# Transformer layers with several attention kinds, dense feed-forward blocks and experts

A Trainium2 kernel in Tile, and a series of changes to it. Each change is traced through the code, then its result is given.

The kernel runs 256 tokens of width 1024 through normalised attention branches, gated merges, feed-forward blocks and an expert layer, with the residual kept in `res`. `Stream` loads weights through rings of SBUF slots and splits them into a high and a low part, and `mm3` forms three tensor-engine products per pair into PSUM banks taken by `pa` and `pb`. The scalar and vector engines evacuate those banks, and `evac_split` writes a result back as a high and a low part. Work that can wait is put in `soon` and `beside`, and `tick` traces it between matmul groups. Recorded dependences between tiles order the engines, while `joined` fixes the scalar and vector order where one phase ends and the next begins.

## The inputs

The reference program's inputs, by name, type and shape:

~~~text
x: float32 [1, 256, 1024]
mem: float32 [1, 256, 1024]
g_mix: float32 [1, 1024]
w_in: float32 [1, 1024, 6664]
b_forget: float32 [1, 8]
g_q_moba: float32 [1, 64]
g_k_moba: float32 [1, 64]
g_q_fox: float32 [1, 64]
g_k_fox: float32 [1, 64]
g_q_mem: float32 [1, 128]
g_k_mem: float32 [1, 128]
g_mem: float32 [1, 1024]
w_mem_kv: float32 [1, 1024, 1024]
w_br_moba: float32 [1, 512, 1024]
w_br_fox: float32 [1, 512, 1024]
w_br_mem: float32 [1, 512, 1024]
w_out: float32 [1, 1024, 1024]
g_ffn: float32 [1, 1024]
w_gate: float32 [1, 1024, 2816]
w_up: float32 [1, 1024, 2816]
w_down: float32 [1, 2816, 1024]
hg_w_in_2: float32 [1024, 4096]
hg_lb_2: float32 [3, 1024]
hg_norm_g_2: float32 [128]
hg_w_out_2: float32 [1024, 1024]
da_w_in_2: float32 [1024, 3072]
da_lam_2: float32 [4, 64]
da_norm_g_2: float32 [128]
da_w_out_2: float32 [1024, 1024]
nsa_w_in_2: float32 [1024, 2584]
nsa_cmp_pe_2: float32 [2, 32, 128]
nsa_cmp_w1_2: float32 [2, 4096, 128]
nsa_cmp_w2_2: float32 [2, 128, 128]
nsa_w_out_2: float32 [1024, 1024]
sb_w_in_2: float32 [1024, 3072]
sb_w_out_2: float32 [1024, 1024]
ffn_w_gate_2: float32 [1, 1024, 2816]
ffn_w_up_2: float32 [1, 1024, 2816]
ffn_w_down_2: float32 [1, 2816, 1024]
moe_w_router_2: float32 [1, 1024, 8]
moe_w_gate_2: float32 [1, 8, 1024, 3584]
moe_w_up_2: float32 [1, 8, 1024, 3584]
moe_w_down_2: float32 [1, 8, 3584, 1024]
ln_g_2: float32 [2, 2, 1024]
ln_b_2: float32 [2, 2, 1024]
~~~

## The kernel

This version passes the check below. Parts that the changes do not touch are left out, as marked.

~~~python
import math
from contextlib import ExitStack
import numpy as np
import concourse.bass as bass
import concourse.tile as tile
from concourse import mybir
from concourse._compat import with_exitstack
F32 = mybir.dt.float32
F32R = mybir.dt.float32r
BF16 = mybir.dt.bfloat16
U32 = mybir.dt.uint32
I32 = mybir.dt.int32
AF = mybir.ActivationFunctionType
ALU = mybir.AluOpType
AX = mybir.AxisListType
PSUM = bass.MemoryType.PSUM
D = 1024
S = 256
KD = D // 128
DFF = 2816
NE = 8
DFE = 3584
NCH = DFE // 512
NEG = -1e30
RAW, HI, LO, LAG = 2, 4, 4, 2
FINE = 4
PRIO, PIECES, PM = 400, 2, 2
QK, ROPE, AVD, AVH = 1, 0, 1, 2
LAM_INIT = 0.8 - 0.6 * math.exp(-0.3 * 1)
ALPHA = 4.0 ** 0.25
MS = {mybir.EngineType.Activation, mybir.EngineType.DVE}
LOGEXP = "natural_log_exp_and_others"
C_ID, C_ONES, C_MISC, C_KEEP = 0, 128, 256, 288
C_F1, C_COSM, C_SINM, C_CAUS, C_F1E = 288, 288, 304, 320, 448
C_HM, C_HME = 448, 768
C_DA, C_COSD, C_SIND, C_DAE = 768, 768, 832, 896
C_RT, C_STRI, C_IOTA, C_N = 896, 896, 1024, 1152
P_QM, P_KM, P_QF, P_KF, P_QC, P_KC, P_HN, P_DN, P_BF, P_LAM, P_LB, P_RG, P_N = 0, 1, 2, 3, 4, 5, 6, 7, 8, 9, 13, 37, 69
def constants():
    c = np.zeros((128, C_N), np.float32)
    p = np.arange(128)
    pos = np.arange(S, dtype=np.float32)
    c[p, C_ID + p] = 1.0
    c[:, C_ONES:C_ONES + 128] = 1.0
    inv_m = (1.0 / (np.float32(500000.0) ** (np.arange(8, dtype=np.float32) * np.float32(2.0) / np.float32(16)))).astype(np.float32)
    inv_d = (np.float32(10000.0) ** (-np.arange(32, dtype=np.float32) / np.float32(32))).astype(np.float32)
    ang_m = (pos[None, :] * inv_m[:, None]).astype(np.float32)
    ang_d = (pos[None, :] * inv_d[:, None]).astype(np.float32)
    for t in range(2):
        tk = slice(t * 128, t * 128 + 128)
        c[:, C_COSM + 8 * t:C_COSM + 8 * t + 8] = np.cos(ang_m[:, tk]).T
        c[:, C_SINM + 8 * t:C_SINM + 8 * t + 8] = np.sin(ang_m[:, tk]).T
        c[:, C_COSD + 32 * t:C_COSD + 32 * t + 32] = np.cos(ang_d[:, tk]).T
        c[:, C_SIND + 32 * t:C_SIND + 32 * t + 32] = np.sin(ang_d[:, tk]).T
    c[:, C_STRI:C_STRI + 128] = (p[:, None] < p[None, :])
    c[:, C_IOTA:C_IOTA + 128] = p[None, :]
    c[:, C_CAUS:C_CAUS + 128] = np.where(p[None, :] <= p[:, None], 0.0, NEG)
    for i, b in enumerate((32, 16, 8, 4, 2)):
        t = p[p % b >= b // 2]
        c[:, C_HM + 64 * i:C_HM + 64 * (i + 1)] = (p[:, None] // b == t[None, :] // b) & (p[:, None] % b < b // 2)
    m = C_MISC
    for r in (0, 64):
        c[r + 8:r + 16, m] = 1.0
        c[r:r + 8, m + 1] = -1.0
        for h in range(8):
            c[r + h, m + 2 + h] = 1.0
            c[r + 8 + h, m + 10 + h] = 1.0
    c[:, m + 18] = p % 64 < 16
    c[:, m + 19] = p % 64 >= 16
    c[:, m + 20:m + 28] = np.arange(8)[None, :]
    return c
def params(i):
    t = np.zeros((128, P_N), np.float32)
    for col, name in ((P_QM, "g_q_moba"), (P_KM, "g_k_moba"), (P_QF, "g_q_fox"), (P_KF, "g_k_fox")):
        t[0:64, col] = i[name][0]
        t[64:128, col] = i[name][0]
    t[:, P_QC] = i["g_q_mem"][0]
    t[:, P_KC] = i["g_k_mem"][0]
    t[:, P_HN] = i["hg_norm_g_2"]
    t[:, P_DN] = i["da_norm_g_2"]
    t[0:80, P_BF] = np.tile(i["b_forget"][0], 10)
    t[0:64, P_LAM:P_LAM + 4] = i["da_lam_2"].T
    t[:, P_LB:P_LB + 24] = i["hg_lb_2"].reshape(3, 8, 128).transpose(2, 0, 1).reshape(128, 24)
    t[:, P_RG:P_RG + 16] = i["g_q_moba"][0][0:16]
# ... lines 85 to 88 left out
    def cols8(w, c0, n):
        out.extend((w, None, 0, 8, c, 256) for c in range(c0, c0 + n, 256))
    def cols4(w, c0, n, rows=D):
        out.extend((w, None, k, 4, c, 512) for c in range(c0, c0 + n, 512) for k in range(0, rows, 512))
    def rows2(w, r0=0, n=D):
        out.extend((w, None, k, 2, 0, D) for k in range(r0, r0 + n, 256))
    def ffn(g, u, d):
        for f in range(0, DFF, 256):
            cols8(g, f, 256)
            cols8(u, f, 256)
            if f:
                rows2(d, f - 256, 256)
        rows2(d, DFF - 256, 256)
# ... lines 102 to 136 left out
class Stream:
# ... lines 138 to 144 left out
    def drop(self, pool):
        r = self.rings["r"]
        i = self.turn["r"] % len(r)
        self.rings["r"], self.turn["r"] = [p for p in r[i:] + r[:i] if p is not pool], 0
    def seek(self, i):
        self.n_load = self.n_split = self.n_use = i
    def grow(self, kind, more):
        self.turn[kind] = len(self.rings[kind])
        self.rings[kind] = self.rings[kind] + list(more)
    def _tile(self, kind, dtype):
# ... lines 155 to 157 left out
        return p.tile([128, 2048], dtype, tag="w" + kind, name="w" + kind, bufs=ring.count(p))
# ... lines 159 to 175 left out
    def ahead(self, n):
        while self.n_split < min(len(self.kinds), self.n_use + n):
            self._split()
    def get(self, ahead=None):
        self.ahead(len(self.rings["h"]) if ahead is None else ahead + 1)
        k = self.kinds[self.n_use][3]
        h, l = self.parts.pop(self.n_use)
        self.n_use += 1
        return (h.rearrange("p (k c) -> p k c", k=k), l.rearrange("p (k c) -> p k c", k=k))
@with_exitstack
def tile_kernel(ctx: ExitStack, tc: tile.TileContext, cst, par, wst, x, mem, g_mix, g_mem, g_ffn, w_forget,
                moe_w_router, ln_g, ln_b, out):
    nc = tc.nc
    V, A, T = nc.vector, nc.scalar, nc.tensor
    kinds, first_expert = plan()
    pool = lambda name, bufs=1, **k: ctx.enter_context(tc.tile_pool(name=name, bufs=bufs, **k))
    const = pool("const")
    wp = pool("wp")
    W = Stream(nc, wst, kinds, [wp] * RAW, [wp] * HI, [wp] * LO)
# ... lines 195 to 199 left out
    def pa(name="pa"):
        return psA.tile([128, 512], F32, tag="A", name=name)
    def pb(name="pb"):
        return psB.tile([128, 512], F32, tag="B", name=name)
    def half(ps):
        return ps.rearrange("p (b t) -> p b t", b=2)
    c1 = ctx.enter_context(ExitStack())
    f1 = c1.enter_context(tc.tile_pool(name="f1", bufs=1))
    cs = const.tile([128, C_KEEP], F32, name="cs")
    pr = const.tile([128, P_N], F32, name="pr")
    res = const.tile([128, 2, D], F32, name="res")
    identb = const.tile([128, 128], BF16, name="identb")
    causb = const.tile([128, 128], BF16, name="causb")
    cf = f1.tile([128, C_F1E - C_F1], F32, name="cf")
    memt = f1.tile([128, 2, D], F32, tag="mg", name="memt")
    wf = f1.tile([128, KD, 8], F32, name="wf")
    def bcast(sp, row):
        t = sp.tile([128, D], F32, tag="gb", name="gb", bufs=2)
        nc.sync.dma_start(out=t, in_=row.partition_broadcast(128))
        return t
    def bcast2(t, l, j):
        for c, row in enumerate((ln_g, ln_b)):
            nc.sync.dma_start(out=t[:, c * D:c * D + D], in_=row[l, j].partition_broadcast(128))
        return t[:, 0:D], t[:, D:2 * D]
    A.preload_act_table_set(LOGEXP)
    warm = f1.tile([128, 128], BF16, name="warm")
# ... lines 226 to 238 left out
    def logexp_after(ins):
        with tc.issue_after(ins.ins):
            A.preload_act_table_set(LOGEXP)
    def rstd_begin(ms, scale, eps):
        v, r = (sm.tile([128, 1], F32, tag=n, name=n, bufs=4) for n in ("nv", "nr"))
# ... lines 244 to 247 left out
    def rstd_end(v, r):
        w = sm.tile([128, 1], F32, tag="nw", name="nw", bufs=4)
# ... lines 250 to 253 left out
    def inv_sqrt(m, eps, between):
        v, r, w = (mo.tile([128, 2], F32, name=n) for n in ("iv", "ir", "iw"))
        i = mo.tile([128, 2], I32, name="ii")
# ... lines 257 to 268 left out
    def urgent():
        return tc.high_priority(offset=PRIO)
    def evac_split(hi, lo, ps):
        A.activation(out=hi, in_=ps, func=AF.Copy)
        V.tensor_tensor(lo, ps, hi.bitcast(F32), op=ALU.subtract)
    def new_x():
        return (act.tile([128, KD, S], F32R, tag="xh", name="xh"), act.tile([128, KD, S], F32R, tag="xl", name="xl"))
    def to_fm(X, src, t, c, bank):
        ps = bank("tp").rearrange("p (k c) -> p k c", k=4)
        for k in range(4):
            T.transpose(ps[:, k], src[:, k * 128:k * 128 + 128], ident)
        r, tk = slice(4 * c, 4 * c + 4), slice(t * 128, t * 128 + 128)
        return lambda: evac_split(X[0][:, r, tk], X[1][:, r, tk], ps)
    def mm3(ps, pairs, first=True, last=True, late=1, mid=None):
        n = len(pairs)
        for i, ((ah, al), (bh, bl)) in enumerate(pairs):
            T.matmul(ps, ah, bh, start=first and i == 0, stop=False)
            if late:
                T.matmul(ps, al, bh, start=False, stop=False)
            else:
                T.matmul(ps, ah, bl, start=False, stop=False)
        if mid is not None:
            mid()
        for i, ((ah, al), (bh, bl)) in enumerate(pairs):
            if late:
                T.matmul(ps, ah, bl, start=False, stop=last and i == n - 1)
            else:
                T.matmul(ps, al, bh, start=False, stop=last and i == n - 1)
    def rms_t(X, src, gb, t, bank, n2):
        st = sm.tile([128, 1], F32, tag="rst", name="rst")
# ... lines 299 to 305 left out
        def turned():
            for c in range(2):
                to_fm(X, n[:, c * 512:c * 512 + 512], t, c, bank)()
        return turned
    beside, soon, ready = [], [], []
    def later(fn, ticks, holds=True):
        soon.append([ticks, fn, holds])
    def tick():
        for s in soon:
            s[0] -= 1
        while soon and soon[0][0] < 0:
            soon.pop(0)[1]()
        while beside and not any(s[2] for s in soon):
            if callable(beside[0]):
                beside.pop(0)()
                return
            if next(beside[0], "end") != "end":
                return
            beside.pop(0)
    def finished():
        while soon or beside:
            tick()
        ready.clear()
    def fm_unit(X, nk=8, cols=256, mid=None):
        wh, wl = W.get()
        outs = []
        for c2 in range(0, cols, 256):
            ps = half(pa("fm"))
            for b in range(2):
                c = slice(c2 + b * 128, c2 + b * 128 + 128)
                mm3(ps[:, b], [((wh[:, k, c], wl[:, k, c]), (X[0][:, k], X[1][:, k])) for k in range(nk)],
                    late=0, mid=mid)
                if nk == 8 or b:
                    tick()
            outs.append(ps)
        return outs
    def tok_cols(X, ahead=None):
        w = [W.get(ahead), W.get(ahead)]
        for t in range(2):
            tk = slice(t * 128, t * 128 + 128)
            ps = pa("tk")
            mm3(ps, [((X[0][:, k, tk], X[1][:, k, tk]), (w[k // 4][0][:, k % 4], w[k // 4][1][:, k % 4]))
                     for k in range(KD)], mid=tick)
            tick()
            yield t, ps
    def rows_acc(y, w, accs, t, first, last, cols=(0, 1)):
        tk = slice(t * 128, t * 128 + 128)
        for c in cols:
            cc = slice(c * 512, c * 512 + 512)
            mm3(accs[2 * t + c], [((y[0][:, k, tk], y[1][:, k, tk]), (w[0][:, k, cc], w[1][:, k, cc]))
                                  for k in range(2)], first, last)
    def blocks2(Y, u):
        return Y[0][:, 2 * u:2 * u + 2], Y[1][:, 2 * u:2 * u + 2]
    def out_proj(Y, accs, after=None):
        for u in range(2):
            w = W.get()
            while (soon or beside) and u not in ready:
                tick()
            for t in range(2):
                rows_acc(blocks2(Y, u), w, accs, t, u == 0, False)
                tick()
            if after is not None:
                after(u)
        w = [W.get(), W.get(2)]
        def tail(t):
            for c in range(2):
                for u in (2, 3):
                    rows_acc(blocks2(Y, u), w[u - 2], accs, t, False, u == 3, (c,))
        return tail
    def joined(tail, finish, start, between=None, early=False):
        with tc.manual_schedule(engines=MS):
            tail(0)
            finish(0)
            tail(1)
            if between is not None:
                between()
            if early:
                later(lambda: finish(1), 0)
            rest0 = start(0)
            if not early:
                finish(1)
            W.ahead(1)
            rest1 = start(1)
            W.ahead(2)
            rest0()
            rest1()
    def ffn_begin(X, ff):
        U = (ff.tile([128, 2, S], F32R, tag="uh", name="uh"), ff.tile([128, 2, S], F32R, tag="ul", name="ul"))
        w = []
        def start(t):
            if t == 0:
                w.extend((W.get(0), W.get(0)))
            tk = slice(t * 128, t * 128 + 128)
            ps = half(pa("gu"))
            for i in range(2):
                mm3(ps[:, i], [((X[0][:, k, tk], X[1][:, k, tk]), (w[i][0][:, k], w[i][1][:, k]))
                               for k in range(KD)])
            def rest():
                sg = ff.tile([128, 2, S], F32, tag="sg", name="sg")
                A.activation(out=sg[:, 0], in_=ps[:, 0], func=AF.Silu)
                V.tensor_tensor(sg[:, 0], sg[:, 0], ps[:, 1], op=ALU.mult)
                tp = pb("tp").rearrange("p (k c) -> p k c", k=4)
                for k in range(2):
                    T.transpose(tp[:, k], sg[:, 0, k * 128:k * 128 + 128], ident)
                evac_split(U[0][:, :, tk], U[1][:, :, tk], tp[:, 0:2])
            return rest
        return start, U
    def ffn(X, U, accs, ff):
        prev = U
        for f in range(256, DFF, 256):
            U = (ff.tile([128, 2, S], F32R, tag="uh", name="uh"), ff.tile([128, 2, S], F32R, tag="ul", name="ul"))
            (pg,) = fm_unit(X)
            sg = ff.tile([128, 2, S], F32, tag="sg", name="sg")
            last_silu = A.activation(out=sg, in_=pg, func=AF.Silu)
            (pu,) = fm_unit(X)
            V.tensor_tensor(sg, sg, pu, op=ALU.mult)
            evac_split(U[0], U[1], sg)
            if f < DFF - 256:
                w = W.get()
                for t in range(2):
                    rows_acc(prev, w, accs, t, f == 256, False)
                prev = U
        logexp_after(last_silu)
        w = [W.get(), W.get(2)]
        def tail(t):
            for c in range(2):
                for y, wd, e in ((prev, w[0], False), (U, w[1], True)):
                    rows_acc(y, wd, accs, t, False, e, (c,))
        return tail
    Xm, X = new_x(), new_x()
    vc = f1.tile([128, 2, 512], F32, name="v", tag="v", bufs=2)
# ... lines 437 to 445 left out
    n2 = f1.tile([128, 2, D], F32, tag="th", name="nrm", bufs=1)
# ... lines 447 to 454 left out
    gq = f1.tile([128, 6], F32, name="gq")
    V.tensor_copy(gq, pr[:, 0:6])
    for c in (P_QM, P_KM):
        V.tensor_scalar(out=gq[:, c:c + 1], in0=gq[:, c:c + 1], scalar1=plain, scalar2=rot, op0=ALU.mult, op1=ALU.add)
    for c, f in ((P_QM, 0.125), (P_QF, 0.125), (P_QC, 128.0 ** -0.5)):
        V.tensor_scalar(out=gq[:, c:c + 1], in0=gq[:, c:c + 1], scalar1=f, scalar2=None, op0=ALU.mult)
    rc = f1.tile([128, 2, 2, 2, 8], F32, name="rc")
    rs = f1.tile([128, 2, 2, 2, 8], F32, name="rs")
    for j in range(2):
        g = pr[:, P_RG + 16 * j:P_RG + 16 * j + 16].rearrange("p (e i) -> p e i", e=2)
        for t in range(2):
            co, si = (cf[:, c - C_F1 + 8 * t:c - C_F1 + 8 * t + 8] for c in (C_COSM, C_SINM))
            V.tensor_tensor(rc[:, j, t], g, co[:, None, :].to_broadcast([128, 2, 8]), op=ALU.mult)
            V.scalar_tensor_tensor(out=rs[:, j, t, 0], in0=g[:, 1], scalar=-1.0, in1=si, op0=ALU.mult, op1=ALU.mult)
            V.tensor_tensor(rs[:, j, t, 1], g[:, 0], si, op=ALU.mult)
    wfh = f1.tile([128, KD, 10, 8], F32R, name="wfh")
    wfl = f1.tile([128, KD, 10, 8], F32R, name="wfl")
    evac_split(wfh, wfl, wf[:, :, None].to_broadcast([128, KD, 10, 8]))
    def row_norms(ps, n, eps, tables=True):
        H = 512 // n
        vw = lambda a: a.rearrange("p (h d) -> p h d", h=H)
        sq = sm.tile([128, 512], F32, tag="sq", name="sq", bufs=2)
        with urgent():
            A.activation(out=sq, in_=ps, func=AF.Square)
            m, r, w = (sm.tile([128, 8], F32, tag=f"q{i}", name=f"q{i}", bufs=2)[:, 0:H] for i in range(3))
            V.tensor_reduce(out=m, in_=vw(sq), axis=AX.X, op=ALU.add)
            V.tensor_scalar(out=m, in0=m, scalar1=1.0 / n, scalar2=eps, op0=ALU.mult, op1=ALU.add)
            if tables:
                A.activation(out=r, in_=m, func=AF.Ln)
                A.activation(out=r, in_=r, func=AF.Exp, scale=-0.5)
            else:
                i = r.bitcast(I32)
                V.tensor_scalar(out=i, in0=m.bitcast(I32), scalar1=1, scalar2=None, op0=ALU.logical_shift_right)
                V.tensor_scalar(out=i, in0=i, scalar1=-1.0, scalar2=float(0x5f3759df), op0=ALU.mult, op1=ALU.add)
            for _ in range(1 if tables else 3):
                V.tensor_tensor(w, r, r, op=ALU.mult)
                V.scalar_tensor_tensor(out=w, in0=w, scalar=-0.5, in1=m, op0=ALU.mult, op1=ALU.mult)
                V.scalar_tensor_tensor(out=r, in0=w, scalar=1.5, in1=r, op0=ALU.add, op1=ALU.mult)
            V.tensor_tensor(vw(sq), vw(ps), r[:, :, None].to_broadcast([128, H, n]), op=ALU.mult)
        return sq
    def turned4(src):
        tp = pb("tp").rearrange("p (k c) -> p k c", k=4)
        for k in range(4):
            T.transpose(tp[:, k], src[:, k * 128:k * 128 + 128], ident)
        return tp
    def qk_norm(X, gcol, n, between=None):
        dst = f1.tile([128, 4, S], F32, name="qk", tag="qk", bufs=4)
        for t, ps in tok_cols(X):
            d = row_norms(ps, n, 1e-6)
            if gcol in (P_QM, P_KM):
                j = gcol - P_QM
                x = d.rearrange("p (h d) -> p h d", h=8)[:, :, 0:16].rearrange("p h (e i) -> p h e i", e=2)
                a, b = (f1.tile([128, 8, 2, 8], F32, tag=f"ro{i}", name=f"ro{i}", bufs=1) for i in range(2))
                V.tensor_tensor(a, x, rc[:, j, t][:, None].to_broadcast([128, 8, 2, 8]), op=ALU.mult)
                for e in range(2):
                    V.tensor_tensor(b[:, :, e], x[:, :, 1 - e], rs[:, j, t, e][:, None].to_broadcast([128, 8, 8]),
                                    op=ALU.mult)
                V.tensor_tensor(x, a, b, op=ALU.add)
            def rest(t=t, d=d):
                A.activation(out=dst[:, :, t * 128:t * 128 + 128], in_=turned4(d), func=AF.Copy,
                             scale=gq[:, gcol:gcol + 1])
            later(rest, QK)
            if between is not None:
                between(t)
        return dst
    def val(X):
        v = f1.tile([128, 2, 512], F32, name="v", tag="v", bufs=2)
        for t, ps in tok_cols(X):
            A.activation(out=v[:, t], in_=ps, func=AF.Copy)
        return v
    def scores(sp, q, k, causal, bias=None, bufs=3, bank=None):
        n0 = 128 if causal else S
        ps = (bank or pb)("sc")[:, 0:n0 + S]
        P = sp.tile([128, 512], F32, name="P", tag="P", bufs=bufs)[:, 0:n0 + S]
        nmx = sm.tile([128, 2], F32, tag="nmx", name="nmx", bufs=4)
        sums = sm.tile([128, 2], F32, tag="sums", name="sums", bufs=4)
# ... lines 531 to 543 left out
    def attention(Y, nh, dh, q, k, v, causal, bias=None):
        hb = 128 // dh
        n0 = 128 if causal else S
        halves = ((0, slice(0, n0)), (1, slice(n0, n0 + S)))
        P, pt, yp = {}, {}, None
        def begin(h):
            P[h], rs = scores(f1, q(h), k(h), causal, bias(h) if bias is not None else None, bufs=3, bank=pa)
            for t, c in halves:
                V.tensor_scalar(out=P[h][:, c], in0=P[h][:, c], scalar1=rs[:, t:t + 1], scalar2=None, op0=ALU.mult)
        def turn(h):
            p = P.pop(h)
            pT = pb("pT").rearrange("p (c t) -> p c t", c=4)
            T.transpose(pT[:, 0], p[:, 0:128], ident)
            T.transpose(pT[:, 1], p[:, n0:n0 + 128], ident)
            T.transpose(pT[:, 2], p[:, n0 + 128:n0 + 256], ident)
            if not causal:
                T.transpose(pT[:, 3], p[:, 128:256], ident)
            pt[h] = f1.tile([128, 4, 128], F32, tag="pt", name="pt", bufs=2)
            n = 3 if causal else 4
            A.activation(out=pt[h][:, 0:n], in_=pT[:, 0:n], func=AF.Copy)
        def weigh(h, yp):
            r = h % (2 * hb)
            o = yp[(h % hb) * dh:(h % hb) * dh + dh, r // hb]
            hv = slice(h * dh, h * dh + dh)
            p = pt.pop(h)
            T.matmul(o, v[:, 0, hv], p[:, 0:2], start=True, stop=False)
            T.matmul(o[:, 128:256], v[:, 1, hv], p[:, 2], start=False, stop=causal)
            if not causal:
                T.matmul(o[:, 0:128], v[:, 1, hv], p[:, 3], start=False, stop=True)
            if r == 2 * hb - 1:
                b2 = h // hb - 1
                evac_split(Y[0][:, b2:b2 + 2], Y[1][:, b2:b2 + 2], yp)
        def step(i):
            nonlocal yp
            h = i - LAG - 1
            if h >= 0:
                if h % (2 * hb) == 0:
                    yp = half(pb("yp"))
                weigh(h, yp)
            if 0 <= i - LAG < nh:
                turn(i - LAG)
            if i < nh:
                begin(i)
        beside.extend(lambda i=i: step(i) for i in range(nh + LAG + 1))
    def pair(t):
        return lambda h: t[64 * (h % 2):64 * (h % 2) + 64, h // 2]
    n2 = f1.tile([128, 2, D], F32, tag="th", name="nrm", bufs=1)
    turned = [rms_t(X, res, gb_mix, t, pa, n2) for t in range(2)]
    kc = qk_norm(Xm, P_KC, 128, lambda t: turned[t]())
    qc = qk_norm(X, P_QC, 128)
    yc = new_x()
    attention(yc, 4, 128, lambda h: qc[:, h], lambda h: kc[:, h], vc, False)
    qm = qk_norm(X, P_QM, 64)
    km = qk_norm(X, P_KM, 64)
    vm = val(X)
    finished()
    ym = tuple(f1.tile([128, 4, S], F32R, name="ym", tag="gb", bufs=2) for _ in range(2))
    attention(ym, 8, 64, pair(qm), pair(km), vm, True)
    mg = f1.tile([128, KD, S], F32, name="mg", tag="mg")
    def branch(Y, first=False):
        th = f1.tile([128, KD, S], F32, name="th", tag="th", bufs=1)
        for u in range(4):
            (ps,) = fm_unit(X)
            A.activation(out=th[:, 2 * u:2 * u + 2], in_=ps, func=AF.Copy)
        logexp_after(A.activation(out=th, in_=th, func=AF.Sigmoid))
        for u in range(2):
            for j, ps in enumerate(fm_unit(Y, nk=4, cols=512)):
                sl = slice(4 * u + 2 * j, 4 * u + 2 * j + 2)
                if first:
                    V.tensor_tensor(mg[:, sl], th[:, sl], ps, op=ALU.mult)
                else:
                    V.tensor_tensor(th[:, sl], th[:, sl], ps, op=ALU.mult)
                    V.tensor_tensor(mg[:, sl], mg[:, sl], th[:, sl], op=ALU.add)
    branch(yc, True)
    qf = qk_norm(X, P_QF, 64)
    kf = qk_norm(X, P_KF, 64)
    fp = pb("fp")[0:80, 0:S]
    mm3(fp, [((wfh[:, k].rearrange("p a b -> p (a b)"), wfl[:, k].rearrange("p a b -> p (a b)")), (X[0][:, k], X[1][:, k]))
             for k in range(KD)])
    fx = f1.tile([80, S], F32, name="fx")
    fa = f1.tile([80, S], F32, name="fa")
    cum = f1.tile([80, S], F32, name="cum")
    V.tensor_scalar(out=fx, in0=fp, scalar1=pr[0:80, P_BF:P_BF + 1], scalar2=None, op0=ALU.add)
    A.activation(out=fa, in_=fx, func=AF.Abs)
    A.activation(out=fa, in_=fa, func=AF.Exp, scale=-1.0)
    A.activation(out=fa, in_=fa, func=AF.Ln, bias=1.0)
    V.scalar_tensor_tensor(out=fx, in0=fx, scalar=0.0, in1=fa, op0=ALU.min, op1=ALU.subtract)
    V.tensor_tensor_scan(out=cum, data0=cs[0:80, C_ONES:C_ONES + 1].to_broadcast([80, S]), data1=fx, initial=0.0,
                         op0=ALU.mult, op1=ALU.add)
    parts = f1.tile([80, S], F32R, name="parts")
    A.activation(out=parts, in_=cum, func=AF.Copy)
    V.tensor_tensor(parts[64:80], cum[64:80], parts[64:80].bitcast(F32), op=ALU.subtract)
    def fox_bias(h):
        m = C_MISC
        fq = f1.tile([80, S], F32R, name="fq", tag="fq", bufs=1)
        fk = f1.tile([80, S], F32R, name="fk", tag="fk", bufs=1)
        V.tensor_scalar(out=fq, in0=parts.bitcast(F32), scalar1=cs[0:80, m:m + 1], scalar2=cs[0:80, m + 2 + h:m + 3 + h],
                        op0=ALU.mult, op1=ALU.add)
        V.tensor_scalar(out=fk, in0=parts.bitcast(F32), scalar1=cs[0:80, m + 1:m + 2], scalar2=cs[0:80, m + 10 + h:m + 11 + h],
                        op0=ALU.mult, op1=ALU.add)
        return fq, fk
    vf = val(X)
    finished()
    yf = new_x()
    attention(yf, 8, 64, pair(qf), pair(kf), vf, True, fox_bias)
    branch(ym)
    finished()
    branch(yf)
    Y = new_x()
    for u in range(4):
        y = blocks2(Y, u)
        evac_split(y[0], y[1], mg[:, 2 * u:2 * u + 2])
    c1.close()
    c2 = ctx.enter_context(ExitStack())
    ff = c2.enter_context(tc.tile_pool(name="f2", bufs=2, reuse_waits="tile"))
    gb_ffn = bcast(ff, g_ffn)
    n2 = ff.tile([128, 2, D], F32, name="nrm", bufs=1)
    accs = [pb("acc") for _ in range(4)]
    tail = out_proj(Y, accs)
    X = new_x()
    start, U = ffn_begin(X, ff)
    def add_res(accs, t, c):
        cc = slice(c * 512, c * 512 + 512)
        V.tensor_tensor(res[:, t, cc], accs[2 * t + c], res[:, t, cc], op=ALU.add)
        return res[:, t, cc]
    def finish(t):
        for c in range(2):
            add_res(accs, t, c)
        rms_t(X, res, gb_ffn, t, pa, n2)()
    joined(tail, finish, start)
    wr = mo.tile([128, KD, 8], F32, name="wrt")
    nc.sync.dma_start(out=wr, in_=moe_w_router)
    ct = mo.tile([128, C_N - C_RT], F32, name="ct")
    nc.sync.dma_start(out=ct, in_=cst[:, C_RT:C_N])
    stri = ct[:, C_STRI - C_RT:C_STRI - C_RT + 128]
    iota = ct[:, C_IOTA - C_RT:C_IOTA - C_RT + 128]
    iota8 = cs[:, C_MISC + 20:C_MISC + 28]
    R = mo.tile([128, KD, 16], F32R, name="wrh")
    evac_split(R[:, :, 0:8], R[:, :, 8:16], wr)
    acc2 = [pb("acc") for _ in range(4)]
    tail = ffn(X, U, acc2, ff)
    X2 = new_x()
    def finish(t):
        place = [to_fm(X2, add_res(acc2, t, c), t, c, pa) for c in range(2)]
        for p in place:
            p()
    def ln_t(X, accs, gb, bb, bank, t):
        st = sm.tile([128, 2, 6], F32, tag="bst", name="bst")
        mv = sm.tile([128, 2], F32, tag="bmv", name="bmv")
        cols = [slice(c * 512, c * 512 + 512) for c in range(2)]
        for c, cc in enumerate(cols):
            V.scalar_tensor_tensor(out=res[:, t, cc], in0=res[:, t, cc], scalar=ALPHA, in1=accs[2 * t + c],
                                   op0=ALU.mult, op1=ALU.add)
            V.bn_stats(out=st[:, c], in_=res[:, t, cc])
        V.bn_aggr(out=mv, in_=st)
        v, r = rstd_begin(mv[:, 1:2], 1.0, 1e-5)
        for cc in cols:
            V.scalar_tensor_tensor(out=res[:, t, cc], in0=res[:, t, cc], scalar=mv[:, 0:1], in1=gb[:, cc],
                                   op0=ALU.subtract, op1=ALU.mult)
        r = rstd_end(v, r)
        place = []
        for c, cc in enumerate(cols):
            V.scalar_tensor_tensor(out=res[:, t, cc], in0=res[:, t, cc], scalar=r, in1=bb[:, cc], op0=ALU.mult,
                                   op1=ALU.add)
            place.append(to_fm(X, res[:, t, cc], t, c, bank))
        for p in place:
            p()
    def val8(v, X, c, ahead=None):
        tok = tok_cols(X, ahead)
        def start(t):
            ps = next(tok)[1]
            return lambda: A.activation(out=v[:, t, c * 512:c * 512 + 512], in_=ps, func=AF.Copy)
# ... lines 716 to 718 left out
    def open_hp():
        nonlocal hp, q0, start
        c2.close()
        hp = ch.enter_context(tc.tile_pool(name="hp", bufs=1, reuse_waits="tile"))
        q0 = hp.tile([128, 4, S], F32, name="hq", tag="hq", bufs=2)
        tok = tok_cols(X2, 0)
        def start(t):
            ps = next(tok)[1]
            def rest():
                g = sm.tile([128, 512], F32, name="qs", tag="sq", bufs=2)
                A.activation(out=g, in_=ps, func=AF.Sigmoid)
                V.tensor_tensor(g, g, ps, op=ALU.mult)
                later(lambda: A.activation(out=q0[:, :, t * 128:t * 128 + 128], in_=turned4(g), func=AF.Copy), 0)
            return rest
    joined(tail, finish, lambda t: start(t), open_hp, True)
    v = hp.tile([128, 2, D], F32, name="v8")
    X = X2
    hc = hp.tile([128, C_HME - C_HM], F32, name="hcs")
    nc.sync.dma_start(out=hc, in_=cst[:, C_HM:C_HME])
    lbr = pr[:, P_LB:P_LB + 24].rearrange("p (r h) -> p r h", r=3)
    le = hp.tile([128, 3, 8], F32, name="le")
    lb = hp.tile([128, 8], F32, name="lb")
    om = hp.tile([128, 8], F32, name="om")
    V.tensor_tensor(lb, lbr[:, 0], lbr[:, 1], op=ALU.max)
    V.tensor_tensor(lb, lb, lbr[:, 2], op=ALU.max)
    V.tensor_tensor(le, lbr, lb[:, None, :].to_broadcast([128, 3, 8]), op=ALU.subtract)
    A.activation(out=le, in_=le, func=AF.Exp)
    V.tensor_tensor(lb, le[:, 0], le[:, 1], op=ALU.add)
# ... lines 747 to 751 left out
    def query_forget(hf, begun=None):
        k, F = (hp.tile([128, 4, S], F32, name=n, tag=n, bufs=2) for n in ("hk", "hf"))
        q = begun or hp.tile([128, 4, S], F32, name="hq", tag="hq", bufs=2)
# ... lines 755 to 767 left out
    def decayed_scores(sc, q, k, F):
        sq = hp.tile([128, 8, 128], F32, name="ssq", tag="ssq", bufs=2)
        cross = hp.tile([128, 4, 128], F32, name="scr", tag="scr", bufs=2)
        def product(ps, st, Q):
            for h in range(4):
                T.matmul(ps[:, h], k[:, h, st * 128:st * 128 + 128], Q[:, h], start=True, stop=True)
        for st in range(2):
            ps = pb("lv").rearrange("p (h t) -> p h t", h=4)
            product(ps, st, q[:, :, st * 128:st * 128 + 128])
            V.tensor_tensor(sq[:, 4 * st:4 * st + 4], ps, ident[:, None, :].to_broadcast([128, 4, 128]), op=ALU.mult)
        yield
        Q = hp.tile([128, 4, S], F32, name="hQ", tag="hQ", bufs=2)
        V.tensor_tensor(Q, q, F, op=ALU.mult)
        dec, b, i = F, 1, 4
        while 2 * b < S:
            ps = pb("lv").rearrange("p (h t) -> p h t", h=8)
            for st in range(2):
                product(ps[:, 4 * st:4 * st + 4], st,
                        Q[:, :, st * 128:st * 128 + 128].rearrange("p h (n e b) -> p h n e b", e=2, b=b)[:, :, :, 1])
            if 2 * b >= 64:
                for r in range(0, 128, 2 * b):
                    A.activation(out=sq[r:r + b, :, r + b:r + 2 * b], in_=ps[r:r + b, :, r // 2:r // 2 + b], func=AF.Copy)
            else:
                mk = hc[:, 64 * i:64 * i + 64].bitcast(U32).rearrange("p (n b) -> p n b", b=b)
                V.copy_predicated(out=sq.rearrange("p h (n e b) -> p h n e b", e=2, b=b)[:, :, :, 1],
                                  mask=mk[:, None].to_broadcast([128, 8, 64 // b, b]),
                                  data=ps.rearrange("p h (n b) -> p h n b", b=b))
            n = 4 * S // (2 * b)
            vw = lambda t: t.rearrange("p h (n e b) -> p (h n) e b", e=2, b=b)
            dv = dec.rearrange("p h (n e) -> p (h n) e", e=2)
            V.tensor_tensor(vw(Q)[:, :, 1], vw(Q)[:, :, 1], dv[:, :, 0:1].to_broadcast([128, n, b]), op=ALU.mult)
            V.tensor_tensor(vw(k)[:, :, 0], vw(k)[:, :, 0], dv[:, :, 1:2].to_broadcast([128, n, b]), op=ALU.mult)
            nd = hp.tile([128, 4, S // (2 * b)], F32, name="nd", tag=f"nd{b}", bufs=1)
            V.tensor_tensor(nd.rearrange("p h n -> p (h n)"), dv[:, :, 0], dv[:, :, 1], op=ALU.mult)
            dec, b, i = nd, 2 * b, i - 1
            yield
        ps = pb("lv").rearrange("p (h t) -> p h t", h=4)
        product(ps, 0, Q[:, :, 128:256])
        A.activation(out=cross, in_=ps, func=AF.Copy)
        sc.append((sq, cross))
        yield
    gate = hp.tile([128, KD, S], F32, name="gate")
    Y = new_x()
    sc = []
    def weighed(u):
        sq, cross = sc[u // 2]
        ps = pb("ov")
        op = ps.rearrange("p (b t d) -> p b t d", b=2, t=2)
        for b in range(2):
            h = 2 * u + b
            hv = slice(h * 128, h * 128 + 128)
            T.matmul(op[:, b, 0], sq[:, h % 4], v[:, 0, hv], start=True, stop=True)
            T.matmul(op[:, b, 1], cross[:, h % 4], v[:, 0, hv], start=True, stop=False)
            T.matmul(op[:, b, 1], sq[:, 4 + h % 4], v[:, 1, hv], start=False, stop=True)
        d = row_norms(ps, 128, 1e-5, False)
        def rest():
            y, g = blocks2(Y, u), gate[:, 2 * u:2 * u + 2]
            yp = turned4(d).rearrange("p (b t) c -> p b (t c)", b=2)
            V.scalar_tensor_tensor(out=g, in0=yp, scalar=gh, in1=g, op0=ALU.mult, op1=ALU.mult)
            evac_split(y[0], y[1], g)
            ready.append(u)
        later(rest, AVH, False)
    def value_half(c):
        start = val8(v, X, c)
        for t in range(2):
            start(t)()
    first = query_forget(0, q0)
    beside.extend((lambda: None, decayed_scores(sc, *first)))
    value_half(0)
    second = query_forget(1)
    beside.extend((lambda: None, decayed_scores(sc, *second), lambda: weighed(0), lambda: weighed(1)))
    value_half(1)
    for u in range(4):
        (ps,) = fm_unit(X, mid=tick if u >= FINE else None)
        last = A.activation(out=gate[:, 2 * u:2 * u + 2], in_=ps, func=AF.Sigmoid)
    logexp_after(last)
    beside.extend((lambda: weighed(2), lambda: weighed(3)))
    acc3 = [pa("acc") for _ in range(4)]
    c3 = ctx.enter_context(ExitStack())
    wln = wx = ff = gb = bb = None
    def open_ffn(u):
        nonlocal wln, wx, ff, gb, bb
        if u == 1:
            finished()
# ... lines 852 to 854 left out
            ff = c3.enter_context(tc.tile_pool(name="f3", bufs=2, reuse_waits="tile"))
            gb, bb = bcast2(ff.tile([128, 2 * D], F32, name="gb", bufs=1), 0, 0)
    tail = out_proj(Y, acc3, open_ffn)
    X3 = new_x()
    start, U = ffn_begin(X3, ff)
    joined(tail, lambda t: ln_t(X3, acc3, gb, bb, pb, t), start)
    W.grow("r", [wx] * 3)
    gb2, bb2 = bcast2(wln.tile([128, 2048], F32, tag="wr", name="gb", bufs=1), 0, 1)
# ... lines 863 to 868 left out
    def roped(scale, ahead=None):
        d = da.tile([128, 4, S], F32, name="dq", tag="dq", bufs=3)
        tok = tok_cols(X4, ahead)
        def start(t):
            ps = next(tok)[1]
            def rest():
                vw = lambda a: a.rearrange("p (h e i) -> p h e i", e=2, i=32)
                a = sm.tile([128, 512], F32, tag="sq", name="ra", bufs=2)
                b = da.tile([128, 512], F32, name="rb", tag="rb", bufs=1)
                co, si = (cd[:, c - C_DA + 32 * t:c - C_DA + 32 * t + 32] for c in (C_COSD, C_SIND))
                with urgent():
                    V.tensor_tensor(vw(a), vw(ps), co[:, None, None].to_broadcast([128, 8, 2, 32]), op=ALU.mult)
                    V.scalar_tensor_tensor(out=vw(b)[:, :, 0], in0=vw(ps)[:, :, 1], scalar=-1.0,
                                           in1=si[:, None].to_broadcast([128, 8, 32]), op0=ALU.mult, op1=ALU.mult)
                    V.tensor_tensor(vw(b)[:, :, 1], vw(ps)[:, :, 0], si[:, None].to_broadcast([128, 8, 32]),
                                    op=ALU.mult)
                    V.tensor_tensor(a, a, b, op=ALU.add)
                later(lambda: A.activation(out=d[:, :, t * 128:t * 128 + 128], in_=turned4(a), func=AF.Copy,
                                           scale=scale), ROPE)
            return rest
        return start, d
    def open_da():
        nonlocal dp, da, cd, first
        c3.close()
        dp = cd_.enter_context(tc.tile_pool(name="da", bufs=1, reuse_waits="tile"))
        da = ca.enter_context(tc.tile_pool(name="da2", bufs=1, reuse_waits="tile"))
        cd = da.tile([128, C_DAE - C_DA], F32, name="cd")
# ... lines 896 to 898 left out
    X = X4
    gb, bb = bcast2(wln.tile([128, 2048], F32, tag="wr", name="gb", bufs=1), 1, 0)
    AT = dp.tile([128, 8, 384], F32, name="AT")
    v = dp.tile([128, 2, D], F32, name="v8")
    nl = dp.tile([128, 1], F32, name="nl")
    gd = dp.tile([128, 1], F32, name="gd")
    lam = da.tile([64, 2], F32, name="lam")
# ... lines 906 to 910 left out
    le2 = da.tile([128, 2], F32, name="le2")
# ... lines 912 to 915 left out
    Y = new_x()
# ... lines 917 to 985 left out
    lg, m8, M0, M, G, rk = (mo.tile([128, 2, 8], F32, name=n) for n in ("lg", "m8", "M0", "M", "G", "rk"))
    i8 = mo.tile([128, 2, 8], U32, name="i8")
    fi = mo.tile([128, 2, 2], F32, name="fi")
    gt = mo.tile([128, 2, 2], F32, name="gt")
# ... lines 990 to 1018 left out
    def silu(ps):
        sg = sm.tile([128, 512], F32, name="sg", tag="sq", bufs=2)
        A.activation(out=sg, in_=ps, func=AF.Silu)
        return sg
    def slots(e, base):
        Pm = mp.tile([128, 2, 128], F32, name="Pm", tag="Pm", bufs=1)
        r = rk[:, :, e]
        if base:
            r = mp.tile([128, 2], F32, name="rb", tag="rb", bufs=1)
# ... lines 1028 to 1031 left out
    def gather(Pm):
        x2 = act.tile([128, 2, KD, 128], F32R, name="xe", tag="xh")
# ... lines 1034 to 1042 left out
    def back(Pm, e):
# ... lines 1044 to 1049 left out
        PT = mp.tile([128, 2, 128], F32R, name="PT", tag="PT", bufs=1)
        gs = mp.tile([128, 1], F32, name="gs", tag="gs", bufs=1)
# ... lines 1052 to 1054 left out
    macc = act.tile([128, 2, D], F32, name="macc", tag="xl")
    yy = act.tile([128, 2, D], F32R, name="yy", tag="xl")
    fst = mo.tile([128, 2, 2, 6], F32, name="fst")
    cmax = mo.tile([128, 1], F32, name="cmax")
    cint = mo.tile([128, 1], I32, name="cint")
# ... lines 1060 to 1076 left out
    def expert(sl, e, nxt, late, begun=None):
        Pm, xe = sl
        accs = ret = prev = turn = None
        def features(turn, U=None):
            U = U or (sm.tile([128, 4, 128], F32R, name="uh", tag="r2", bufs=1),
                 mp.tile([128, 4, 128], F32R, name="ul", tag="ul", bufs=1))
# ... lines 1083 to 1093 left out
        def scaled(n):
            cc = slice(n * 512, n * 512 + 512)
            if nxt is None:
                exact[n] = sm.tile([128, 512], F32, name="ye", tag="sq", bufs=2)
# ... lines 1098 to 1114 left out
        for c in range(NCH + 1):
# ... lines 1116 to 1118 left out
            elif c < NCH:
                for g in range(2):
# ... lines 1121 to 1127 left out
                    if g == 0:
                        sg = sm.tile([128, 512], F32, name="sg", tag="sq", bufs=2)
# ... lines 1130 to 1135 left out
            if c == NCH - 1:
                if nxt is None:
                    W.ahead(2)
                    x2 = act.tile([128, 2, 4, 128], F32R, name="ue", tag="xh")
# ... lines 1140 to 1178 left out
    with tc.manual_schedule(engines=MS):
# ... lines 1180 to 1203 left out
        gbf, bbf = bcast2(wln.tile([128, 2048], F32, tag="wr", name="gb", bufs=1), 1, 1)
# ... lines 1205 to 1208 left out
    mv = mo.tile([128, 2, 2], F32, name="mv")
# ... lines 1210 to 1231 left out
    def rows(w):
        return np.ascontiguousarray(w.reshape(KD, 128, -1).transpose(1, 0, 2))
# ... lines 1234 to 1237 left out
def kernel(**inputs):
# ... lines 1239 to 1242 left out
    args = [nc.dram_tensor(n, a.shape, mybir.dt.from_np(a.dtype), kind="ExternalInput").ap()
            for n, a in arrays.items()]
    args.append(nc.dram_tensor("out_0_dram", (S, D), F32, kind="ExternalOutput").ap())
# ... lines 1246 to 1250 left out
~~~

## The check

Each version is built for the chip and then run in the instruction-level simulator with its race detector on. The run must end, and the outputs must be finite and agree with the reference within bounds. A version can fail by a data race (a PSUM bank conflict among them), a semaphore race, a deadlock, NaN or inf, wrong values, a read of memory that it has not written, or a refusal by the build. The simulator fills memory that was never written with NaN and refuses most reads of bytes that still belong to an earlier tile. Tile gives a tile its slot at its first write; tiles of one tag take their slots in the order in which the code first writes them, while other ready work may be reordered; a deadlock over slots is found when the kernel is built.

## Change 1, to the kernel above

~~~diff
--- before.py
+++ after.py
@@ -23,7 +23,6 @@
 NCH = DFE // 512
 NEG = -1e30
 RAW, HI, LO, LAG = 2, 4, 4, 2
-FINE = 4
 PRIO, PIECES, PM = 400, 2, 2
 QK, ROPE, AVD, AVH = 1, 0, 1, 2
 LAM_INIT = 0.8 - 0.6 * math.exp(-0.3 * 1)
@@ -326,7 +325,7 @@
         while soon or beside:
             tick()
         ready.clear()
-    def fm_unit(X, nk=8, cols=256, mid=None):
+    def fm_unit(X, nk=8, cols=256):
         wh, wl = W.get()
         outs = []
         for c2 in range(0, cols, 256):
@@ -334,7 +333,7 @@
             for b in range(2):
                 c = slice(c2 + b * 128, c2 + b * 128 + 128)
                 mm3(ps[:, b], [((wh[:, k, c], wl[:, k, c]), (X[0][:, k], X[1][:, k])) for k in range(nk)],
-                    late=0, mid=mid)
+                    late=0)
                 if nk == 8 or b:
                     tick()
             outs.append(ps)
@@ -372,18 +371,15 @@
                 for u in (2, 3):
                     rows_acc(blocks2(Y, u), w[u - 2], accs, t, False, u == 3, (c,))
         return tail
-    def joined(tail, finish, start, between=None, early=False):
+    def joined(tail, finish, start, between=None):
         with tc.manual_schedule(engines=MS):
             tail(0)
             finish(0)
             tail(1)
             if between is not None:
                 between()
-            if early:
-                later(lambda: finish(1), 0)
             rest0 = start(0)
-            if not early:
-                finish(1)
+            finish(1)
             W.ahead(1)
             rest1 = start(1)
             W.ahead(2)
@@ -504,7 +500,7 @@
             if gcol in (P_QM, P_KM):
                 j = gcol - P_QM
                 x = d.rearrange("p (h d) -> p h d", h=8)[:, :, 0:16].rearrange("p h (e i) -> p h e i", e=2)
-                a, b = (f1.tile([128, 8, 2, 8], F32, tag=f"ro{i}", name=f"ro{i}", bufs=1) for i in range(2))
+                a, b = (f1.tile([128, 8, 2, 8], F32, tag=f"ro{i}", name=f"ro{i}", bufs=2) for i in range(2))
                 V.tensor_tensor(a, x, rc[:, j, t][:, None].to_broadcast([128, 8, 2, 8]), op=ALU.mult)
                 for e in range(2):
                     V.tensor_tensor(b[:, :, e], x[:, :, 1 - e], rs[:, j, t, e][:, None].to_broadcast([128, 8, 8]),
@@ -730,7 +726,7 @@
                 V.tensor_tensor(g, g, ps, op=ALU.mult)
                 later(lambda: A.activation(out=q0[:, :, t * 128:t * 128 + 128], in_=turned4(g), func=AF.Copy), 0)
             return rest
-    joined(tail, finish, lambda t: start(t), open_hp, True)
+    joined(tail, finish, lambda t: start(t), open_hp)
     v = hp.tile([128, 2, D], F32, name="v8")
     X = X2
     hc = hp.tile([128, C_HME - C_HM], F32, name="hcs")
@@ -805,7 +801,6 @@
         product(ps, 0, Q[:, :, 128:256])
         A.activation(out=cross, in_=ps, func=AF.Copy)
         sc.append((sq, cross))
-        yield
     gate = hp.tile([128, KD, S], F32, name="gate")
     Y = new_x()
     sc = []
@@ -838,7 +833,7 @@
     beside.extend((lambda: None, decayed_scores(sc, *second), lambda: weighed(0), lambda: weighed(1)))
     value_half(1)
     for u in range(4):
-        (ps,) = fm_unit(X, mid=tick if u >= FINE else None)
+        (ps,) = fm_unit(X)
         last = A.activation(out=gate[:, 2 * u:2 * u + 2], in_=ps, func=AF.Sigmoid)
     logexp_after(last)
     beside.extend((lambda: weighed(2), lambda: weighed(3)))
~~~

The change removes the `mid` argument and `FINE`, runs `finish(1)` after `start(0)` in every `joined` call, gives `ro0` and `ro1` two slots, and drops the last `yield` of `decayed_scores`. Two things are to be checked: whether `finish(1)` can get its `pa` banks while `start(0)` still holds one, and whether `sc` holds its pair before `weighed` reads it.

`accs` holds four `pb` banks at once and `acc3` holds four `pa` banks. The PSUM page of the Trainium skill gives eight banks in all, so each pool has four. Of the printed joins only that of `open_hp` passed `early`. There `acc2` lies in `pb`, and `finish(0)` takes two `pa` banks that its own `evac_split` calls read before `start(0)` is traced. `start(0)` holds one bank until `rest0`. `finish(1)` needs two, which makes three of four. `start(1)` takes the fourth and still stands after `finish(1)`, whose token half it reads.

In `decayed_scores` the line `sc.append((sq, cross))` is now the last statement. `tick` pops the generator once `next(beside[0], "end")` returns `"end"`, which is after that append, and only then goes on to the next entry. `beside` lists both generators ahead of `weighed(0)`, so `sc[0]` and `sc[1]` exist when it reads.

`FINE` was 4 and `u` ran from 0 to 3, so `mid` was always `None` there.

Verdict: it passes the check.

Result: the version passed the check.

## Change 2, on top of change 1

~~~diff
--- before.py
+++ after.py
@@ -58,7 +58,7 @@
         t = p[p % b >= b // 2]
         c[:, C_HM + 64 * i:C_HM + 64 * (i + 1)] = (p[:, None] // b == t[None, :] // b) & (p[:, None] % b < b // 2)
     m = C_MISC
-    for r in (0, 64):
+    for r in (0, 32):
         c[r + 8:r + 16, m] = 1.0
         c[r:r + 8, m + 1] = -1.0
         for h in range(8):
@@ -77,7 +77,7 @@
     t[:, P_KC] = i["g_k_mem"][0]
     t[:, P_HN] = i["hg_norm_g_2"]
     t[:, P_DN] = i["da_norm_g_2"]
-    t[0:80, P_BF] = np.tile(i["b_forget"][0], 10)
+    t[0:48, P_BF] = np.tile(i["b_forget"][0], 6)
     t[0:64, P_LAM:P_LAM + 4] = i["da_lam_2"].T
     t[:, P_LB:P_LB + 24] = i["hg_lb_2"].reshape(3, 8, 128).transpose(2, 0, 1).reshape(128, 24)
     t[:, P_RG:P_RG + 16] = i["g_q_moba"][0][0:16]
@@ -463,9 +463,10 @@
             V.tensor_tensor(rc[:, j, t], g, co[:, None, :].to_broadcast([128, 2, 8]), op=ALU.mult)
             V.scalar_tensor_tensor(out=rs[:, j, t, 0], in0=g[:, 1], scalar=-1.0, in1=si, op0=ALU.mult, op1=ALU.mult)
             V.tensor_tensor(rs[:, j, t, 1], g[:, 0], si, op=ALU.mult)
-    wfh = f1.tile([128, KD, 10, 8], F32R, name="wfh")
-    wfl = f1.tile([128, KD, 10, 8], F32R, name="wfl")
-    evac_split(wfh, wfl, wf[:, :, None].to_broadcast([128, KD, 10, 8]))
+    wfh = f1.tile([128, KD, 48], F32R, name="wfh")
+    wfl = f1.tile([128, KD, 48], F32R, name="wfl")
+    for j in range(6):
+        evac_split(wfh[:, :, 8 * j:8 * j + 8], wfl[:, :, 8 * j:8 * j + 8], wf)
     def row_norms(ps, n, eps, tables=True):
         H = 512 // n
         vw = lambda a: a.rearrange("p (h d) -> p h d", h=H)
@@ -613,29 +614,28 @@
     branch(yc, True)
     qf = qk_norm(X, P_QF, 64)
     kf = qk_norm(X, P_KF, 64)
-    fp = pb("fp")[0:80, 0:S]
-    mm3(fp, [((wfh[:, k].rearrange("p a b -> p (a b)"), wfl[:, k].rearrange("p a b -> p (a b)")), (X[0][:, k], X[1][:, k]))
-             for k in range(KD)])
-    fx = f1.tile([80, S], F32, name="fx")
-    fa = f1.tile([80, S], F32, name="fa")
-    cum = f1.tile([80, S], F32, name="cum")
-    V.tensor_scalar(out=fx, in0=fp, scalar1=pr[0:80, P_BF:P_BF + 1], scalar2=None, op0=ALU.add)
+    fp = pb("fp")[0:48, 0:S]
+    mm3(fp, [((wfh[:, k], wfl[:, k]), (X[0][:, k], X[1][:, k])) for k in range(KD)])
+    fx = f1.tile([48, S], F32, name="fx")
+    fa = f1.tile([48, S], F32, name="fa")
+    cum = f1.tile([48, S], F32, name="cum")
+    V.tensor_scalar(out=fx, in0=fp, scalar1=pr[0:48, P_BF:P_BF + 1], scalar2=None, op0=ALU.add)
     A.activation(out=fa, in_=fx, func=AF.Abs)
     A.activation(out=fa, in_=fa, func=AF.Exp, scale=-1.0)
     A.activation(out=fa, in_=fa, func=AF.Ln, bias=1.0)
     V.scalar_tensor_tensor(out=fx, in0=fx, scalar=0.0, in1=fa, op0=ALU.min, op1=ALU.subtract)
-    V.tensor_tensor_scan(out=cum, data0=cs[0:80, C_ONES:C_ONES + 1].to_broadcast([80, S]), data1=fx, initial=0.0,
+    V.tensor_tensor_scan(out=cum, data0=cs[0:48, C_ONES:C_ONES + 1].to_broadcast([48, S]), data1=fx, initial=0.0,
                          op0=ALU.mult, op1=ALU.add)
-    parts = f1.tile([80, S], F32R, name="parts")
+    parts = f1.tile([48, S], F32R, name="parts")
     A.activation(out=parts, in_=cum, func=AF.Copy)
-    V.tensor_tensor(parts[64:80], cum[64:80], parts[64:80].bitcast(F32), op=ALU.subtract)
+    V.tensor_tensor(parts[32:48], cum[32:48], parts[32:48].bitcast(F32), op=ALU.subtract)
     def fox_bias(h):
         m = C_MISC
-        fq = f1.tile([80, S], F32R, name="fq", tag="fq", bufs=1)
-        fk = f1.tile([80, S], F32R, name="fk", tag="fk", bufs=1)
-        V.tensor_scalar(out=fq, in0=parts.bitcast(F32), scalar1=cs[0:80, m:m + 1], scalar2=cs[0:80, m + 2 + h:m + 3 + h],
+        fq = f1.tile([48, S], F32R, name="fq", tag="fq", bufs=2)
+        fk = f1.tile([48, S], F32R, name="fk", tag="fk", bufs=2)
+        V.tensor_scalar(out=fq, in0=parts.bitcast(F32), scalar1=cs[0:48, m:m + 1], scalar2=cs[0:48, m + 2 + h:m + 3 + h],
                         op0=ALU.mult, op1=ALU.add)
-        V.tensor_scalar(out=fk, in0=parts.bitcast(F32), scalar1=cs[0:80, m + 1:m + 2], scalar2=cs[0:80, m + 10 + h:m + 11 + h],
+        V.tensor_scalar(out=fk, in0=parts.bitcast(F32), scalar1=cs[0:48, m + 1:m + 2], scalar2=cs[0:48, m + 10 + h:m + 11 + h],
                         op0=ALU.mult, op1=ALU.add)
         return fq, fk
     vf = val(X)
@@ -680,9 +680,8 @@
     tail = ffn(X, U, acc2, ff)
     X2 = new_x()
     def finish(t):
-        place = [to_fm(X2, add_res(acc2, t, c), t, c, pa) for c in range(2)]
-        for p in place:
-            p()
+        for c in range(2):
+            to_fm(X2, add_res(acc2, t, c), t, c, pa)()
     def ln_t(X, accs, gb, bb, bank, t):
         st = sm.tile([128, 2, 6], F32, tag="bst", name="bst")
         mv = sm.tile([128, 2], F32, tag="bmv", name="bmv")
~~~

The change moves the forget-gate residual rows from 64–79 to 32–47, gives `fq` and `fk` two slots, and has `finish` place each block at once. Two things are to be checked: whether rows 16 to 31 of `fq` and `fk` are finite and add nothing to the scores, and whether `f1` has room for the second slots of `fq` and `fk`.

`np.tile(i["b_forget"][0], 6)` and the six copies in `wfh` and `wfl` give rows 0 to 47 of `fx` real forget values, so `parts` is finite on rows 16 to 31. `constants` sets nothing on those rows in columns `m` to `m + 17`, so `fq` and `fk` are 0 there and add nothing. The second slots of `fq` and `fk` take 1,024 bytes each per partition. `wfh` and `wfl` each fall from 2,560 to 1,536 bytes, so `f1` does not grow.

What decides is the row count. `scores` opens one bank, `ps = (bank or pb)("sc")[:, 0:n0 + S]`, for the product of `q` and `k` and for the bias product. For head 1, `pair` puts `q` and `k` on partitions 64 to 127, a 64-row tile at row 64. `fq` and `fk` now span 48 rows from partition 0, a 64-row tile at row 0; 80 rows needed the whole array.

By the PSUM page of the Trainium skill, different row tiles of one mode must not write one bank quadrant together. Tensor-engine program order does not separate them, so the two products race, on a chip too.

Verdict: it fails with a data race.

Result: the version failed with a data race.

~~~text
PsumBankConflict: PSUM bank conflict (core 0): PE WRITE(sc_1998) and the earlier PE WRITE(sc_1998) both use PSUM bank 3, partitions 0-31, and nothing orders them: the earlier instruction is PE instruction #1173 and engine PE is only synchronized with PE instructions through #1092. PSUM collision: two Tensor Engine matmuls from different row tiles (stationary operands at SBUF partitions 64 and 0, tiling mode 64x128) write the same PSUM bank quadrant (partitions 0-127 and 0-127) without ordering. The PE array runs different row tiles of one tiling mode concurrently; on trn2 this is NRT error 1004 (PSUM_COLLISION) at 4 or more fp32 columns per matmul and silently wrong sums at 1-2 columns. Order the two with a semaphore wait, or put them on different banks. (neuron-cc's scheduler fences such pairs, in a pass concourse does not run; Tile serializes the accesses to each PSUM bank.)
[cut]
~~~

## Change 3, on top of change 1

~~~diff
--- before.py
+++ after.py
@@ -58,7 +58,7 @@
         t = p[p % b >= b // 2]
         c[:, C_HM + 64 * i:C_HM + 64 * (i + 1)] = (p[:, None] // b == t[None, :] // b) & (p[:, None] % b < b // 2)
     m = C_MISC
-    for r in (0, 64):
+    for r in (0, 32):
         c[r + 8:r + 16, m] = 1.0
         c[r:r + 8, m + 1] = -1.0
         for h in range(8):
@@ -463,9 +463,10 @@
             V.tensor_tensor(rc[:, j, t], g, co[:, None, :].to_broadcast([128, 2, 8]), op=ALU.mult)
             V.scalar_tensor_tensor(out=rs[:, j, t, 0], in0=g[:, 1], scalar=-1.0, in1=si, op0=ALU.mult, op1=ALU.mult)
             V.tensor_tensor(rs[:, j, t, 1], g[:, 0], si, op=ALU.mult)
-    wfh = f1.tile([128, KD, 10, 8], F32R, name="wfh")
-    wfl = f1.tile([128, KD, 10, 8], F32R, name="wfl")
-    evac_split(wfh, wfl, wf[:, :, None].to_broadcast([128, KD, 10, 8]))
+    wfh = f1.tile([128, KD, 48], F32R, name="wfh")
+    wfl = f1.tile([128, KD, 48], F32R, name="wfl")
+    for j in range(6):
+        evac_split(wfh[:, :, 8 * j:8 * j + 8], wfl[:, :, 8 * j:8 * j + 8], wf)
     def row_norms(ps, n, eps, tables=True):
         H = 512 // n
         vw = lambda a: a.rearrange("p (h d) -> p h d", h=H)
@@ -500,7 +501,7 @@
             if gcol in (P_QM, P_KM):
                 j = gcol - P_QM
                 x = d.rearrange("p (h d) -> p h d", h=8)[:, :, 0:16].rearrange("p h (e i) -> p h e i", e=2)
-                a, b = (f1.tile([128, 8, 2, 8], F32, tag=f"ro{i}", name=f"ro{i}", bufs=2) for i in range(2))
+                a, b = (f1.tile([128, 8, 2, 8], F32, tag=f"ro{i}", name=f"ro{i}", bufs=1) for i in range(2))
                 V.tensor_tensor(a, x, rc[:, j, t][:, None].to_broadcast([128, 8, 2, 8]), op=ALU.mult)
                 for e in range(2):
                     V.tensor_tensor(b[:, :, e], x[:, :, 1 - e], rs[:, j, t, e][:, None].to_broadcast([128, 8, 8]),
@@ -613,29 +614,28 @@
     branch(yc, True)
     qf = qk_norm(X, P_QF, 64)
     kf = qk_norm(X, P_KF, 64)
-    fp = pb("fp")[0:80, 0:S]
-    mm3(fp, [((wfh[:, k].rearrange("p a b -> p (a b)"), wfl[:, k].rearrange("p a b -> p (a b)")), (X[0][:, k], X[1][:, k]))
-             for k in range(KD)])
-    fx = f1.tile([80, S], F32, name="fx")
-    fa = f1.tile([80, S], F32, name="fa")
-    cum = f1.tile([80, S], F32, name="cum")
-    V.tensor_scalar(out=fx, in0=fp, scalar1=pr[0:80, P_BF:P_BF + 1], scalar2=None, op0=ALU.add)
+    fp = pb("fp")[0:48, 0:S]
+    mm3(fp, [((wfh[:, k], wfl[:, k]), (X[0][:, k], X[1][:, k])) for k in range(KD)])
+    fx = f1.tile([48, S], F32, name="fx")
+    fa = f1.tile([48, S], F32, name="fa")
+    cum = f1.tile([48, S], F32, name="cum")
+    V.tensor_scalar(out=fx, in0=fp, scalar1=pr[0:48, P_BF:P_BF + 1], scalar2=None, op0=ALU.add)
     A.activation(out=fa, in_=fx, func=AF.Abs)
     A.activation(out=fa, in_=fa, func=AF.Exp, scale=-1.0)
     A.activation(out=fa, in_=fa, func=AF.Ln, bias=1.0)
     V.scalar_tensor_tensor(out=fx, in0=fx, scalar=0.0, in1=fa, op0=ALU.min, op1=ALU.subtract)
-    V.tensor_tensor_scan(out=cum, data0=cs[0:80, C_ONES:C_ONES + 1].to_broadcast([80, S]), data1=fx, initial=0.0,
+    V.tensor_tensor_scan(out=cum, data0=cs[0:48, C_ONES:C_ONES + 1].to_broadcast([48, S]), data1=fx, initial=0.0,
                          op0=ALU.mult, op1=ALU.add)
-    parts = f1.tile([80, S], F32R, name="parts")
+    parts = f1.tile([48, S], F32R, name="parts")
     A.activation(out=parts, in_=cum, func=AF.Copy)
-    V.tensor_tensor(parts[64:80], cum[64:80], parts[64:80].bitcast(F32), op=ALU.subtract)
+    V.tensor_tensor(parts[32:48], cum[32:48], parts[32:48].bitcast(F32), op=ALU.subtract)
     def fox_bias(h):
         m = C_MISC
-        fq = f1.tile([80, S], F32R, name="fq", tag="fq", bufs=1)
-        fk = f1.tile([80, S], F32R, name="fk", tag="fk", bufs=1)
-        V.tensor_scalar(out=fq, in0=parts.bitcast(F32), scalar1=cs[0:80, m:m + 1], scalar2=cs[0:80, m + 2 + h:m + 3 + h],
+        fq = f1.tile([48, S], F32R, name="fq", tag="fq", bufs=1)
+        fk = f1.tile([48, S], F32R, name="fk", tag="fk", bufs=1)
+        V.tensor_scalar(out=fq, in0=parts.bitcast(F32), scalar1=cs[0:48, m:m + 1], scalar2=cs[0:48, m + 2 + h:m + 3 + h],
                         op0=ALU.mult, op1=ALU.add)
-        V.tensor_scalar(out=fk, in0=parts.bitcast(F32), scalar1=cs[0:80, m + 1:m + 2], scalar2=cs[0:80, m + 10 + h:m + 11 + h],
+        V.tensor_scalar(out=fk, in0=parts.bitcast(F32), scalar1=cs[0:48, m + 1:m + 2], scalar2=cs[0:48, m + 10 + h:m + 11 + h],
                         op0=ALU.mult, op1=ALU.add)
         return fq, fk
     vf = val(X)
@@ -680,9 +680,8 @@
     tail = ffn(X, U, acc2, ff)
     X2 = new_x()
     def finish(t):
-        place = [to_fm(X2, add_res(acc2, t, c), t, c, pa) for c in range(2)]
-        for p in place:
-            p()
+        for c in range(2):
+            to_fm(X2, add_res(acc2, t, c), t, c, pa)()
     def ln_t(X, accs, gb, bb, bank, t):
         st = sm.tile([128, 2, 6], F32, tag="bst", name="bst")
         mv = sm.tile([128, 2], F32, tag="bmv", name="bmv")
~~~

The change moves the forget-gate residual rows from 64–79 to 32–47, returns `ro0` and `ro1` to one slot, and has `finish` place each block at once. Two things are to be checked: whether the constants, `P_BF`, `wfh` and `parts` agree on all 48 rows, with rows 16–31 adding nothing, and whether each rewrite of `ro0` and `ro1` follows their last read.

Column `8 * j + i` of `wfh` is column `i` of `wf` for six values of `j`, and `P_BF` still repeats `b_forget` over 80 rows, so rows 0 to 47 of `fp` agree with their bias. `parts[32:48]` holds the residuals, and `constants` marks rows 0 to 15 and 32 to 47. Rows 16 to 31 are multiplied by 0 and have 0 added, so they contribute nothing. For `ro0` and `ro1`, `V.tensor_tensor(x, a, b, op=ALU.add)` is the last read, and the next token half's write stands after it on the same engine. Both places hold.

The third place is the score bank. `begin` hands `q(h)`, `k(h)` and `bias(h)` to `scores`, which opens one `ps`. For odd `h`, `pair` selects partitions 64 to 127, a 64-row tile at row 64. The bias operands had 80 rows, which needs the full array. At 48 rows they fit a 64-row tile at row 0.

These are two row tiles of one tiling mode, which run concurrently. The Trainium skill's PSUM page makes their writes to one bank quadrant a collision unless software separates them, and sharing the tensor queue does not. Head 1 races, on a chip as well.

Verdict: it fails with a data race.

Result: the version failed with a data race.

~~~text
PsumBankConflict: PSUM bank conflict (core 0): PE WRITE(sc_1998) and the earlier PE WRITE(sc_1998) both use PSUM bank 3, partitions 0-31, and nothing orders them: the earlier instruction is PE instruction #1173 and engine PE is only synchronized with PE instructions through #1148. PSUM collision: two Tensor Engine matmuls from different row tiles (stationary operands at SBUF partitions 64 and 0, tiling mode 64x128) write the same PSUM bank quadrant (partitions 0-127 and 0-127) without ordering. The PE array runs different row tiles of one tiling mode concurrently; on trn2 this is NRT error 1004 (PSUM_COLLISION) at 4 or more fp32 columns per matmul and silently wrong sums at 1-2 columns. Order the two with a semaphore wait, or put them on different banks. (neuron-cc's scheduler fences such pairs, in a pass concourse does not run; Tile serializes the accesses to each PSUM bank.)
[cut]
~~~
